# A change to a kernel

A Trainium2 kernel in raw Bass. Each change is traced through the code before it is run; then its result is given, and at the end why.

## The inputs

From the reference program:

~~~python
D_MODEL = 1024
BATCH = 1
SEQ = 256
DEPTH = 2
N_EVEN = (DEPTH + 1) // 2
N_ODD = DEPTH // 2
HEAD_DIM = 64
ATT_HEADS = D_MODEL // (2 * HEAD_DIM)
ATT_WIDTH = ATT_HEADS * HEAD_DIM
ROPE_DIM = HEAD_DIM // 4
ROPE_THETA = 500000.0
DILATED_BRANCHES = ((128, 1), (512, 4), (2048, 16))
ATT_BLOCK = 128
NEG_INF = -1e30
SSM_WIDTH = D_MODEL - ATT_WIDTH
SSM_GROUP = 16
SSM_GROUPS = SSM_WIDTH // SSM_GROUP
SSM_STATE = 64
EVEN_IN = 3 * ATT_WIDTH + SSM_WIDTH
LRU_WIDTH = D_MODEL
LRU_BLOCKS = 4
LRU_BLOCK_DIM = LRU_WIDTH // LRU_BLOCKS
CONV_WIDTH = 4
RG_C = 8.0
FFN_HIDDEN = -(-8 * D_MODEL // (3 * 256)) * 256
NORM_EPS = 1e-6
GRID_W = 64
ROPE_THETA_2 = 10000.0
Q_BLOCK = 128
EPS = 1e-6
N_MIXERS = 2
N_MEM = 256
MEM_HEADS = 4
MEM_HEAD_DIM = 128
MEM_W = MEM_HEADS * MEM_HEAD_DIM
MLA_HEADS = 8
MLA_Q_RANK = 384
MLA_KV_RANK = 256
MLA_NOPE = 128
MLA_ROPE = 64
MLA_V = 128
MLA_IN_W = MLA_Q_RANK + MLA_KV_RANK + MLA_ROPE
GQA_HEADS = 8
GQA_KV_HEADS = 2
GQA_HEAD_DIM = 128
def setup_inputs(seed=0):
    out = dict(first_inputs(seed))
    for name, value in second_inputs(seed + 1).items():
        if name != "x":
            out[name + "_2"] = value
    return out
def setup_inputs(seed=0):
    import zlib
    import numpy as np
    out = dict(_drawn_inputs(seed))
    spreads = {}
    factors = {'s5_a_re': 8.0,
     'rg_conv_b': 2.902,
     'rg_b_r': 8.0,
     'rg_b_i': 8.0,
     'mem_norm_2': 8.0,
     'norm_mix_2': 6.133,
     'memq_norm_2': 8.0,
     'memk_norm_2': 8.0,
     'mla_q_a_norm_2': 8.0,
     'mla_kv_a_norm_2': 8.0,
     'mla_q_norm_2': 8.0,
     'mla_k_norm_2': 8.0,
     'gqa_q_norm_2': 8.0,
     'gqa_k_norm_2': 8.0}
    for name, (base, spread) in spreads.items():
        noise = np.random.default_rng([zlib.crc32(name.encode()), seed]).standard_normal(out[name].shape)
        drawn = base * np.exp(spread * noise) if base else spread * noise
        out[name] = __import__('jax').numpy.asarray(drawn.astype(out[name].dtype))
    for name, factor in factors.items():
        out[name] = (out[name] * factor).astype(out[name].dtype)
    return out
~~~

## The kernel

This version passes the check below. Parts that the changes do not touch are left out, as marked.

~~~python
import numpy as np
import concourse.bass as bass
from concourse import mybir
from collections import namedtuple
from contextlib import ExitStack
F = 2816
CH = 2048
NR = 3
NW = 3
EV_OUT = (0, 2, 4, 6)
OUT0 = (0, 2, 8, 10, 4, 6)
def cut(name, lead, k0, nk, cols):
# ... lines 13 to 74 left out
def pack(inputs, order):
    out = np.zeros((len(order), 128, CH), np.float32)
# ... lines 77 to 133 left out
def rope_tables(dim):
    row = np.repeat(np.arange(4, dtype=np.float32), 64)
    col = np.tile(np.arange(64, dtype=np.float32), 4)
    ax = dim // 2
    inv = (np.float32(10000.0) ** (-np.arange(0, ax, 2, dtype=np.float32) / np.float32(ax))).astype(np.float32)
    cs, sn = [], []
    for pos in (row, col):
# ... lines 141 to 172 left out
SIGNALS = """w0 w1 w2 hi lo used
    c_c c_id c_x0 c_x1 c_p c_i c_t c_B c_C c_m c_S c_bc c_tb c_gr c_mem c_o0 c_o1
    fills half turn hthi htlo x yg sq var rs hi2 rowsq hsq
# ... lines 176 to 192 left out
def program(nc, A, PLAN, NCH):
    f32, f32r, i32 = mybir.dt.float32, mybir.dt.float32r, mybir.dt.int32
    ALU, ACT, AX = mybir.AluOpType, mybir.ActivationFunctionType, mybir.AxisListType
    MUL, ADD, SUB = ALU.mult, ALU.add, ALU.subtract
# ... lines 197 to 202 left out
    with top:
        S = Signals(*[top.enter_context(nc.semaphore("s_" + n)) for n in SIGNALS.split()])
# ... lines 205 to 208 left out
        HTh, HTl = sb("HTh", [128, 8, 256], f32r), sb("HTl", [128, 8, 256], f32r)
        with ExitStack() as sc:
# ... lines 211 to 213 left out
            CQ_, _ = sb("CQ", [128, 16, 32]), sb("YAlgap", [128, 512])
# ... lines 215 to 217 left out
        RAW = sb("RAW", [128, NR, CH])
        WH, WL = sb("WH", [128, NW, CH], f32r), sb("WL", [128, NW, CH], f32r)
# ... lines 220 to 226 left out
        PS = top.enter_context(nc.psum_tensor("PS", [128, 8, 512], f32))
        def col(name, i=0, n=1):
            return cst[:, COL[name] + i:COL[name] + i + n]
# ... lines 230 to 332 left out
        def mem_tile(i, k):
            if i:
                return HTh, HTl, k
# ... lines 336 to 342 left out
        def x_n(ed, t, half):
            return 4 * (ed - 1) + 2 * t + half + 1
        def turn_n(ed, t, j):
            return 4 * ed + 2 * t + j + 1
        def htlo_n(ed, t, k):
            return 16 * ed + 8 * t + k + 1
# ... lines 349 to 353 left out
            return dict(parts=[(QTn[:, h, :], KTn[:, h, :]), (QTp[:, h // 2, :], KPT[:, h % 2, :])],
                        v=[VV[:, kt, 128 * h:128 * h + 128] for kt in range(2)], banks=(6, 7), at=128 * (h % 4))
        HEADS2 = [mla_head(h) for h in range(4)]
        HEADS2 += [dict(parts=[(QMT[:, h, :], KM[0][:, h, :])], v=[VM[0][:, kt, 128 * h:128 * h + 128] for kt in range(2)],
                        banks=(4, 5), at=128 * h) for h in range(4)]
        HEADS2 += [mla_head(h) for h in range(4, 8)]
        HEADS3 = [dict(parts=[(QTg[:, h, :], KTg[:, h // 4, :])],
                       v=[Zg[2][:, kt, 256 + 128 * (h // 4):384 + 128 * (h // 4)] for kt in range(2)],
                       banks=((6, 7), (4, 5))[h // 4], at=128 * (h % 4)) for h in range(8)]
        HEADS3 += [dict(parts=[(QMg[:, h, :], KM[1][:, h, :])], v=[VM[1][:, kt, 128 * h:128 * h + 128] for kt in range(2)],
                        banks=(6, 7), at=128 * h) for h in range(4)]
        def pe(e):
            def mm3(out, ah, al, bh, bl, start, stop):
                e.matmul(out, ah, bh, start=start, stop=False)
                e.matmul(out, ah, bl, start=False, stop=False)
                return e.matmul(out, al, bh, start=False, stop=stop)
            def transp(out, src):
                p = src.shape[0]
                return e.transpose(out, src, ident[0:p, 0:p])
            def product(c, out, src, k, t, w, start, stop):
                hi, lo = src
                ts = slice(128 * t, 128 * t + 128)
                return mm3(out, hi[:, k, ts], lo[:, k, ts], WH[:, c % NW, w], WL[:, c % NW, w], start, stop)
            def four(b, src, jp, before=None):
                for j in range(2):
                    for t in range(2):
                        if before:
                            before(j, t)
                        o = j * 256 + t * 128
                        tk = transp(PS[:, b, o:o + 128], src[:, t, 128 * (2 * jp + j):128 * (2 * jp + j) + 128])
                return tk
            def turn(ed, t, halves=(0, 1)):
                for j in halves:
                    if ed:
                        e.wait_ge(S.x, x_n(ed, t, j))
                    for i in range(4):
                        k = 4 * j + i
                        tk = transp(PS[:, 4 + 2 * t + j, 128 * i:128 * i + 128], X[:, t, 128 * k:128 * k + 128])
# ... lines 392 to 399 stand in the diff
                return e.matmul(out, HTl[:, k, ts], WH[:, c % NW, w], start=False, stop=k == 7)
            def first_edge():
                for c in range(2):
                    for t in range(2):
                        for i in range(4):
                            k = 4 * c + i
                            if t == 0 and c == 0:
                                e.wait_ge(S.lo, i + 1)
                            elif t == 0 and i == 0:
                                e.wait_ge(S.lo1, 1)
                            elif t == 0 and i == 2:
                                e.wait_ge(S.lo, 5)
                            tk = edge_product(0, c, PS[:, t, :], t, k, slice(512 * i, 512 * i + 512))
                            if c == 0 and t == 0 and i == 0:
                                e.wait_ge(S.c_x1, 16)
                                turn(0, 1, (0,))
                            elif c == 0 and t == 1 and i == 0:
                                turn(0, 1, (1,))
                    tk.then_inc(S.used, 1)
            def edge_mm(cs, per, N, banks, ed):
                for t in range(2):
                    for k in range(8):
                        c, w = cs[k // per], slice((k % per) * N, (k % per + 1) * N)
                        if t == 0 and k % per == 0:
                            e.wait_ge(S.lo, c + 4)
                        tk = edge_product(ed, c, PS[:, banks[t], 0:N], t, k, w)
                        if t == 0 and k == WHEN[ed]:
                            turn(ed, 1, (0,))
                        elif t == 0 and k == WHEN[ed] + 1:
                            turn(ed, 1, (1,))
                        elif t and k % per == per - 1:
                            tk.then_inc(S.used, 1)
            def rows_mm(cs, per, nkt, N, src, banks, before=None, hook=None, off=0, keep=None, at=None):
                k = 0
                for ci, c in enumerate(cs):
                    e.wait_ge(S.lo, c + 4)
                    last = min(k + per, nkt) - 1
                    while k <= last:
                        for t in range(2):
                            if before:
                                before(k, t)
                            w = slice(off + (k % per) * N, off + (k % per + 1) * N)
                            hi, lo, kk = src(k) if callable(src) else (*src, k)
                            tk = product(c, PS[:, banks[t], 0:N], (hi, lo), kk, t, w, k == 0, k == nkt - 1)
                        if k == last:
                            tk.then_inc(keep or S.used, 1)
                        for fn in at[k] if at and k in at else ():
                            fn()
# ... lines 448 to 464 stand in the diff
                for ci, c in enumerate(cs[:-2]):
                    e.wait_ge(S.lo, c + 4)
                    before(ci)
                    for t in range(2):
                        for k in (2 * ci, 2 * ci + 1):
                            tk = both(c, k, t)
                    tk.then_inc(S.used, 1)
                    if ci == 0 and behind:
                        behind()
                for t in range(2):
                    for i in range(4):
                        c = cs[n - 2 + i // 2]
# ... lines 477 to 483 stand in the diff
                            tk.then_inc(S.used, 1)
            def ffn(f, ed):
                cs = PLAN[FFNS[f]]
                AN = FB[f][4]
                def fold(g):
                    b = 4 + g % 2
                    if g > 1:
                        e.wait_ge(S.ylo, fold_n(f, g - 2))
                    for t in range(2):
                        e.wait_ge(S.an, gt_n(f, g, t))
                        for j in range(2):
                            o = j * 256 + t * 128
                            tk = transp(PS[:, b, o:o + 128], AN[:, g % 2, t, 128 * j:128 * j + 128])
                    tk.then_inc(S.fold, 1)
                edge_mm(cs[0:2], 4, 512, FPAIRS[0], ed)
                for g in range(1, 11):
                    def freed(k, t):
                        if k == 0 and g > 2:
                            e.wait_ge(S.an, gt_n(f, g - 3, t))
                    rows_mm(cs[2 * g:2 * g + 2], 4, 8, 512, (HTh, HTl), FPAIRS[g % 3], freed)
                    fold(g - 1)
                wide_mm(cs[22:], ed + 1, lambda k: ydst(f, k), lambda ci: e.wait_ge(S.ylo, fold_n(f, ci)), lambda: fold(10))
            def b_turn():
                e.wait_ge(S.pd, PD["AB_"])
                for ri in range(2):
                    for q in range(4):
                        tk = transp(PS[:, 6 + ri, 128 * q:128 * q + 128], AB[:, ri, 4 * q:4 * q + 4, :].rearrange("p j c -> p (j c)"))
                tk.then_inc(S.bet, 1)
            def direct_terms():
                e.wait_ge(S.pd, PD["CF"])
                e.wait_ge(S.bbe, 2)
                for q in range(4):
                    for ri in range(2):
                        for j in range(4):
                            tk = e.matmul(PS[32 * j:32 * j + 32, 6, 32 * q:32 * q + 32], BS[:, ri, 4 * q + j, :], CFo[:, ri, 4 * q + j, :],
                                          start=q == 0 and ri == 0, stop=q == 3 and ri == 1)
                tk.then_inc(S.k0p, 1)
            def b_u(q):
                if q:
                    e.wait_ge(S.bread, q)
                for half in range(2):
                    if half:
                        e.wait_ge(S.bhalf, q + 1)
                    for par, B in enumerate((BBe, BB)):
                        for ri in range(2):
                            for j in (2 * half, 2 * half + 1):
                                rows, o = slice(32 * j, 32 * j + 32), 256 * half + 128 * ri
                                tk = e.matmul(PS[:, 4 + j % 2, o:o + 128], B[rows, ri, q, :], uT[rows, q, par:256:2],
                                              start=half == 0 and par == 0 and ri == 0, stop=half == 1 and par == 1 and ri == 1)
                    tk.then_inc(S.bu if half else S.bhalf, 1)
            def c_h(q):
# ... lines 535 to 540 left out
                for j in range(4):
                    rows = slice(32 * j, 32 * j + 32)
# ... lines 543 to 552 left out
            def glu():
# ... lines 554 to 556 left out
                for k in range(4):
                    for m in range(4):
                        w = slice(512 * k + 128 * m, 512 * k + 128 * m + 128)
                        tk = mm3(PS[:, 4 + m // 2, 256 * (m % 2):256 * (m % 2) + 256], WH[:, c % NW, w], WL[:, c % NW, w],
                                 YAh[:, 8 + k, :], YAl[:, 8 + k, :], k == 0 and m % 2 == 0, k == 3 and m % 2 == 1)
                tk.then_inc(S.used, 1)
            def attention0():
                def products(h):
                    b, pr = h % 2, slice(64 * (h % 2), 64 * (h % 2) + 64)
# ... lines 566 to 679 left out
            HT = (HTh, HTl)
            e.wait_ge(S.c_id, 16)
            e.wait_ge(S.c_x0, 16)
            turn(0, 0)
# ... lines 684 to 726 left out
            wide_mm(PLAN["ev_out"], 1, lambda k: (YAh, YAl, EV_OUT[k // 2] + k % 2), ev_ready, ev_behind)
# ... lines 728 to 736 left out
            def gates(i, bks, free):
# ... lines 738 to 740 left out
                for n in range(4):
                    free(n)
                    for j in range(2):
                        for k in range(2):
                            o = 512 * n + 256 * k + 128 * j
                            tk = mm3(PS[:, bks[n], 256 * j:256 * j + 256], WH[:, c % NW, o:o + 128], WL[:, c % NW, o:o + 128],
# ... lines 747 to 776 left out
            wide_mm(PLAN["od_out"], 3, lambda k: (YAh, YAl, k), out_ready, lambda: od_turn(3))
# ... lines 778 to 866 left out
            wide_mm(PLAN["out0"], 5, lambda k: (YAh, YAl, OUT0[k // 2] + k % 2), lambda ci: e.wait_ge(S.ol, 3 + ci), lambda: finish2(8))
# ... lines 868 to 885 left out
            def pvfree3(h):
                if h == 0:
                    e.wait_ge(S.z, ZEV["g1"] + 2)
                elif h == 4:
                    e.wait_ge(S.gout, GT["g3"] + 2)
            products3, attend3, finish3 = attention_ahead(20, HEADS3, P3, PT3, Y3, ready3, fill3, pvfree3)
            edge_mm(PLAN["gqa0"], 4, 512, (0, 1), 6)
            rows_mm(PLAN["gqa2"], 4, 8, 512, HT, (2, 3))
            rows_mm(PLAN["gqa1"], 4, 8, 512, HT, (6, 7), at={3: [lambda: gain_turn(Zg[0], "g0", (4, 5))]})
            rows_mm(PLAN["gqa3"], 4, 8, 512, HT, (4, 5), g3_free,
                    at={1: [lambda: gain_turn(Zg[2], "g2", (2, 3), k_ready3, 2)], 5: [lambda: products3(0)], 6: [lambda: products3(1)]})
            attend3()
            wide_mm(PLAN["out1"], 7, lambda k: (YAh, YAl, k), lambda ci: e.wait_ge(S.ol, 9 + ci), lambda: finish3(8))
            ffn(3, 7)
        def act(e):
            n_split = [1]
            def split_hi(c, w=slice(0, CH)):
                e.activation(WH[:, c % NW, w], RAW[:, c % NR, w], ACT.Copy).then_inc(S.hi, 1)
            def feed(c, ed=0):
                while n_split[0] <= min(c + NW, NCH - 1):
                    n = n_split[0]
                    e.wait_ge((S.w0, S.w1, S.w2)[n % NR], 16 * ((n - 1) // NR + 1))
                    if n >= NW:
                        e.wait_ge(S.used, n - NW + 1)
                    if ed:
                        e.activation(WH[:, n % NW, 0:1024], RAW[:, n % NR, 0:1024], ACT.Copy).then_inc(S.hi2, 1)
                        split_hi(n, slice(1024, CH))
                    else:
                        split_hi(n)
                    n_split[0] = n + 1
            def copy(out, src, scale=1.0):
                return e.activation(out, src, ACT.Copy, scale=scale)
            GAINS = (("norm_mix_pre", 0), ("norm_ffn_pre", 0), ("norm_mix_pre", 8), ("norm_ffn_pre", 8),
                     ("norm_mix_2", 0), ("norm_ffn_2", 0), ("norm_mix_2", 8), ("norm_ffn_2", 8))
            def turn(ed, t, then=None):
                name, gi = GAINS[ed]
                ts = slice(128 * t, 128 * t + 128)
                for j in range(2):
# ... lines 924 to 931 stand in the diff
                return e.activation(out, src, ACT.Square, scale=n ** -0.5, accum_out=total)
            def row_squares(ed):
                for t in range(2):
                    if t:
                        e.wait_ge(S.rowsq, 2 * ed + 1)
                    squares(JK[:, :], X[:, t, :], 1024, st[:, 2 + t:3 + t]).then_inc(S.rowsq, 1)
            def post_squares(ed, t):
                if ed == 3 and t == 0:
                    e.wait_ge(S.hsum, HSUM["memk0"])
                if t:
                    e.wait_ge(S.sq, 2 * (ed - 1) + 1)
                squares(JK[:, :].rearrange("p (a b) -> p a b", a=2), PS[:, 2 * t:2 * t + 2, :], 1024, st[:, t:t + 1]).then_inc(S.sq, 1)
            def edge_mm(cs, ed):
                turn(ed, 1)
                feed(cs[0] - 1)
                row_squares(ed)
                feed(cs[0])
            def rows_mm(cs, hook=None, last=True):
                for ci, c in enumerate(cs):
                    if last or ci < len(cs) - 1:
                        feed(c)
                    if hook:
                        hook(ci)
            def wide_mm(cs, ed, behind=None, after=()):
                post = 1 <= ed <= 4
                for ci, c in enumerate(cs[:-2]):
                    if ci == 0 and behind:
                        behind()
                    feed(c)
                    if ci < len(after):
                        after[ci]()
                if post:
                    e.wait_ge(S.half, ed)
                    post_squares(ed, 0)
                feed(cs[-2], ed if ed < 8 else 0)
                def second(j):
                    if post and j == 0:
                        e.wait_ge(S.used, cs[-1] + 1)
                        post_squares(ed, 1)
                if ed < 8:
                    turn(ed, 0, second)
            def ffn(f, ed, beside=None):
# ... lines 974 to 984 left out
                def fold(g):
                    hi, lo, j = ydst(f, 2 * g)
                    e.wait_ge(S.fold, fold_n(f, g))
                    copy(hi[:, j:j + 2, :], pair(4 + g % 2), 0.5).then_inc(S.yhi, 1)
# ... lines 989 to 997 left out
                wide_mm(cs[22:], ed + 1, lambda: fold(10))
# ... lines 999 to 1008 left out
            def evac(banks, dst, sem, n=512, scaled=True):
                for t in range(2):
                    copy(dst[:, t, 0:n], PS[:, banks[t], 0:n], st[:, 2 + t:3 + t] if scaled else 1.0).then_inc(sem, 1)
            def gain_turn(name, dst, gain, bks, tiles=4):
                for jp in range(tiles // 2):
                    e.wait_ge(S.gturn, GT[name] + jp + 1)
                    copy(dst(2 * jp), pair(bks[jp]), gain).then_inc(S.gout, 1)
            def mem_hi(i):
                for j in range(4):
                    e.wait_ge(S.mt, 4 * i + j + 1)
                    for k in (2 * j, 2 * j + 1):
                        hi, _, kk = mem_tile(i, k)
                        tk = copy(hi[:, kk, :], PS[:, MEM_BANKS[i][j], 256 * (k % 2):256 * (k % 2) + 256], col("mem_norm_2", k))
# ... lines 1022 to 1027 left out
            def mem_k(i, bks, kz):
                for t in range(2):
                    copy(kz[:, t, :], PS[:, bks[t], :], st[:, 16 + t:17 + t]).then_inc(S.kz, 1)
            def mem_v(i, bks):
                for t in range(2):
                    copy(VM[i][:, t, :], PS[:, bks[t], :], st[:, 16 + t:17 + t]).then_inc(S.vm, 1)
# ... lines 1034 to 1037 left out
            copy(st[:, 62:64], mh[:, 0:2])
            e.wait_ge(S.c_c, 16)
            e.activation(DT, col("s5_log_dt", 0, 16), ACT.Exp).then_inc(S.pa, 1)
            e.wait_ge(S.pd, PD["R"])
            e.activation(R, R, ACT.Exp).then_inc(S.pa, 1)
            def first_split(i):
                e.wait_ge((S.w0a, S.w0b, S.w0c, S.w0d)[i], 16)
                split_hi(0, slice(512 * i, 512 * i + 512))
            turn(0, 0, lambda j: first_split(j))
            first_split(2)
            first_split(3)
            def second_split(j):
                if j == 0:
                    e.wait_ge(S.w1, 16)
                    e.activation(WH[:, 1, 0:1024], RAW[:, 1, 0:1024], ACT.Copy).then_inc(S.hi1, 1)
                    split_hi(1, slice(1024, CH))
                    n_split[0] = 2
            turn(0, 1, second_split)
            def angles(q):
# ... lines 1057 to 1062 left out
                for j in range(4):
                    tk = copy(C[:, JJ[j], :], tt[:, 0:256:2], PH[:, 4 * q + j:4 * q + j + 1])
# ... lines 1065 to 1079 left out
            def gelu():
# ... lines 1081 to 1083 left out
                copy(YAh[:, 8:12, :], yq[:, :, :]).then_inc(S.gh, 1)
            def pairs(n, dst, banks, scale=1.0):
                for jp in range(2):
                    e.wait_ge(S.uq, 2 * n + jp + 1)
                    copy(dst[:, 2 * jp:2 * jp + 2, :], pair(banks[jp]), scale).then_inc(S.pairs, 1)
# ... lines 1089 to 1121 left out
            for ri in range(2):
                copy(BBe[:, ri, :, :], PS[:, 6 + ri, :].rearrange("p (q s) -> p q s", q=4)).then_inc(S.bbe, 1)
# ... lines 1124 to 1132 left out
            copy(K0[:, :, :], PS[:, 6, 0:128].rearrange("p (q o) -> p q o", q=4)).then_inc(S.k0, 1)
# ... lines 1134 to 1151 left out
            def attn_out(n, b, i0):
                e.wait_ge(S.ytp, n)
                copy(YAh[:, i0:i0 + 2, :], pair(b)).then_inc(S.oh, 1)
            def attention0():
                for h in range(10):
# ... lines 1157 to 1164 left out
                    if 0 <= h - 1 < 8:
# ... lines 1166 to 1169 left out
                        copy(dst[:, 0:256], src[:, 0:256])
                        copy(dst[:, 384:512], src[:, 384:512]).then_inc(S.pta, 1)
# ... lines 1172 to 1175 left out
            def gated():
# ... lines 1177 to 1181 left out
                copy(YAh[:, 4:8, :], T0[:, :, :]).then_inc(S.glua, 1)
            attention0()
            wide_mm(PLAN["ev_out"], 1, lambda: attn_out(2, 7, 2), (gated,))
            def decay_rates(g):
                if g == 1:
                    e.activation(L(0), col("rg_lam", 0, 8), ACT.Abs).then_inc(S.lama, 1)
# ... lines 1188 to 1191 left out
            def od_evac(g, pr):
                for t in range(2):
                    copy(ZN[:, g % 2, t, :], PS[:, pr[t], :], st[:, 2 + t:3 + t]).then_inc(S.zo, 1)
            def od_turn(g):
                for jp in range(2):
                    i0 = (4 * g + 2 * jp) % 8
                    e.wait_ge(S.zt, 2 * g + jp + 1)
                    if g < 2:
                        copy(XB[:, i0:i0 + 2, 3:259], pair(4 + jp))
                        for i in range(2):
                            tk = e.activation(XC[:, i0 + i, :], pair(4 + jp)[:, i, :], ACT.Identity,
                                              bias=col("rg_conv_b", i0 + i), scale=col("rg_conv_w", 24 + i0 + i))
# ... lines 1204 to 1206 left out
            def conv_parts(g):
                e.wait_ge(S.conv, g + 1)
                copy(YAh[:, 4 * g:4 * g + 4, :], XC[:, 4 * g:4 * g + 4, :]).then_inc(S.cph, 1)
            def gates_tanh(i, bks, ns):
                for n in ns:
# ... lines 1212 to 1215 left out
                    hb, gi = 2 * i + n // 2, n % 2
                    for j in range(2):
                        tk = e.activation((TR, TI)[gi][:, 2 * hb + j, :], PS[:, bks[n], 256 * j:256 * j + 256], ACT.Tanh,
                                          bias=L(gi)[:, 2 * hb + j:2 * hb + j + 1], scale=0.5)
# ... lines 1220 to 1228 left out
            def gates_square(i):
                al = slice(4 * i, 4 * i + 4)
# ... lines 1231 to 1233 left out
            def gates_root(i):
                al = slice(4 * i, 4 * i + 4)
                e.wait_ge(S.b2, i + 1)
                e.activation(HS[:, al, :], HS[:, al, :], ACT.Sqrt, scale=0.25).then_inc(S.b3, 1)
            def gates_out(ns):
                for n in ns:
                    e.wait_ge(S.b8, n + 1)
                    copy(YAh[:, 2 * n:2 * n + 2, :], HS[:, 2 * n:2 * n + 2, :]).then_inc(S.b9, 1)
# ... lines 1242 to 1282 left out
            gain_turn("memk0", lambda j: KM[0][:, j:j + 2, :], col("memk_norm_2", 0), (4, 5))
# ... lines 1284 to 1295 left out
            wide_mm(PLAN["od_out"], 3, last_heads)
            ffn(1, 3)
            def c_turn(n, ks, b):
                e.wait_ge(S.ct, n)
                for i, k in enumerate(ks):
                    gain = col("mla_q_a_norm_2", k) if k < 3 else col("mla_kv_a_norm_2", k - 3)
                    tk = copy(CTh[:, k, :], PS[:, b, 256 * i:256 * i + 256], gain)
# ... lines 1303 to 1327 left out
            def fill2(h):
# ... lines 1329 to 1334 left out
                elif h == 5:
                    gain_turn("kt1", lambda j: KTn[:, 4 + j:6 + j, :], col("mla_kn"), (4, 5))
# ... lines 1337 to 1357 left out
            copy(KPT[0:64, 0, :], PS[0:64, 7, 0:256])
            copy(KPT[64:128, 1, :], PS[64:128, 7, 0:256]).then_inc(S.kpt, 1)
# ... lines 1360 to 1379 left out
            gain_turn("kt0", lambda j: KTn[:, j:j + 2, :], col("mla_kn"), (6, 7))
# ... lines 1381 to 1391 left out
            gain_turn("memk1", lambda j: KM[1][:, j:j + 2, :], col("memk_norm_2", 1), (0, 1))
# ... lines 1393 to 1401 left out
            wide_mm(PLAN["out0"], 5, lambda: attn_group(8, HEADS2, 2, 4))
            ffn(2, 5)
            edge_mm(PLAN["gqa0"], 6)
            e.wait_ge(S.rs, RSTD["row6"])
            z_evac("g0", PLAN["gqa0"][1], (0, 1), Zg[0], scaled=True)
            feed(PLAN["gqa0"][1])
            head_norm("g0", two(Zg[0]), 4, 128, "g0")
            feed(PLAN["gqa2"][0])
            z_evac("g2", PLAN["gqa2"][1], (2, 3), Zg[2], scaled=True)
            e.wait_ge(S.hsq, HSQ["g0"] + 8)
            head_norm("g2", two(Zg[2], 0, 256), 2, 128, "g2")
            feed(PLAN["gqa2"][1])
            e.wait_ge(S.gq, 2)
            gain_turn("g0", lambda j: QTg[:, j:j + 2, :], gqg[:, 1:2], (4, 5))
            feed(PLAN["gqa1"][0])
            z_evac("g1", PLAN["gqa1"][1], (6, 7), Zg[1], scaled=True)
            e.wait_ge(S.hsq, HSQ["g2"] + 4)
            head_norm("g1", two(Zg[1]), 4, 128, "g1")
            gain_turn("g2", lambda j: KTg[:, :, :], 1.0, (2, 3), 2)
            feed(PLAN["gqa1"][1])
            feed(PLAN["gqa3"][0])
            def fill3(h):
                if h == 1:
                    z_evac("g3", PLAN["gqa3"][1], (4, 5), Zg[3], scaled=True)
                elif h == 2:
                    gain_turn("g1", lambda j: QTg[:, 4 + j:6 + j, :], gqg[:, 1:2], (4, 5))
                    e.wait_ge(S.hsq, HSQ["g1"] + 8)
                    head_norm("g3", two(Zg[3]), 4, 128, "g3")
                elif h == 5:
                    gain_turn("g3", lambda j: QMg[:, j:j + 2, :], gqg[:, 0:1], (4, 5))
                elif h == 7:
                    feed(PLAN["gqa3"][1])
            attention_ahead(20, HEADS3, P3, M3, den3, fill3, (0, 4))
            wide_mm(PLAN["out1"], 7, lambda: attn_group(20, HEADS3, 2, 8))
            ffn(3, 7)
            for t in range(2):
                e.wait_ge(S.x, x_n(8, t, 1))
                e.dma_start(A["out"][128 * t:128 * t + 128, 512:1024], X[:, t, 512:1024]).then_inc(S.c_o1, 16)
            e.wait_ge(S.c_o1, 32)
        def dve(e):
            n_split = [1]
# ... lines 1443 to 1456 stand in the diff
                    return e.tensor_tensor(out, src, hi.bitcast(f32), SUB)
                return e.scalar_tensor_tensor(out, src, gain, hi.bitcast(f32), MUL, SUB)
            GAINS = (("norm_mix_pre", 0), ("norm_ffn_pre", 0), ("norm_mix_pre", 8), ("norm_ffn_pre", 8),
                     ("norm_mix_2", 0), ("norm_ffn_2", 0), ("norm_mix_2", 8), ("norm_ffn_2", 8))
            def turn(ed, t, then=None):
# ... lines 1462 to 1468 stand in the diff
                    if then:
                        then(j)
            def add(ed, t):
                for hf in range(2):
                    x = X[:, t, 512 * hf:512 * hf + 512]
                    e.tensor_tensor(x, PS[:, 2 * t + hf, :], x, ADD).then_inc(S.x, 1)
            def post_gain(ed, t):
                e.wait_ge(S.sq, 2 * (ed - 1) + t + 1)
                for hf in range(2):
                    cs = slice(512 * hf, 512 * hf + 512)
                    e.tensor_tensor(YG[:, t, cs], PS[:, 2 * t + hf, :], BC[:, cs], MUL).then_inc(S.yg, 1)
            def post_add(ed, t):
                e.wait_ge(S.rs, RSTD[f"p{ed}{t}"])
                for hf in range(2):
                    x = X[:, t, 512 * hf:512 * hf + 512]
                    e.wait_ge(S.yg, 4 * (ed - 1) + 2 * t + hf + 1)
                    e.scalar_tensor_tensor(x, YG[:, t, 512 * hf:512 * hf + 512], st[:, t:t + 1], x, MUL, ADD).then_inc(S.x, 1)
            def edge_mm(cs, ed):
                turn(ed, 1)
                feed(cs[0] - 1)
                feed(cs[0])
            def rows_mm(cs, hook=None):
                for ci, c in enumerate(cs):
                    feed(c)
                    if hook:
                        hook(ci)
            def wide_mm(cs, ed, behind=None, after=()):
                for ci, c in enumerate(cs[:-2]):
                    if ci == 0 and behind:
                        behind()
                    feed(c)
                    if ci < len(after):
                        after[ci]()
                if ed <= 4:
# ... lines 1503 to 1519 stand in the diff
                def gate(g):
                    p = FPAIRS[g % 3]
                    for t in range(2):
                        e.wait_ge(S.th, gt_n(f, g, t))
                        e.scalar_tensor_tensor(SG[:, g % 2, t, :], TH[:, g % 2, t, :], 1.0, PS[:, p[t], 0:256], ADD, MUL).then_inc(S.sg, 1)
                        if g > 1 and t == 0:
                            e.wait_ge(S.fold, fold_n(f, g - 2))
                        e.wait_ge(S.sg, gt_n(f, g, t))
                        e.scalar_tensor_tensor(AN[:, g % 2, t, :], PS[:, p[t], 256:512], st[:, 6 + t:7 + t], SG[:, g % 2, t, :],
                                               MUL, MUL).then_inc(S.an, 1)
                def fold(g):
                    hi, lo, j = ydst(f, 2 * g)
                    e.wait_ge(S.yhi, fold_n(f, g))
                    rest(lo[:, j:j + 2, :], pair(4 + g % 2), hi[:, j:j + 2, :], 0.5).then_inc(S.ylo, 1)
                edge_mm(cs[0:2], ed)
                e.wait_ge(S.rs, RSTD[f"row{ed}"])
                e.tensor_tensor(st[:, 6:8], st[:, 2:4], st[:, 2:4], MUL)
                e.tensor_scalar(st[:, 4:6], st[:, 2:4], 0.5, None, MUL).then_inc(S.rsx, 1)
                gate(0)
                for g in range(1, 11):
                    feed(cs[2 * g])
                    feed(cs[2 * g + 1])
                    fold(g - 1)
                    gate(g)
                    if beside:
                        beside(g)
                wide_mm(cs[22:], ed + 1, lambda: fold(10))
            def mem_lo(i):
                for j in range(4):
                    e.wait_ge(S.mhi, 4 * i + j + 1)
                    for k in (2 * j, 2 * j + 1):
                        hi, lo, kk = mem_tile(i, k)
                        rest(lo[:, kk, :], PS[:, MEM_BANKS[i][j], 256 * (k % 2):256 * (k % 2) + 256], hi[:, kk, :],
                             col("mem_norm_2", k)).then_inc(S.mlo, 1)
            def scaled(name, zs, nh, d):
                e.wait_ge(S.rs, RSTD[name])
                for n, z in enumerate(zs):
# ... lines 1557 to 1563 left out
            def reduce_2pi(x, n):
# ... lines 1565 to 1567 left out
                e.tensor_scalar(n, n, MAGIC, None, SUB).then_inc(S.pd, pd.up())
# ... lines 1569 to 1573 left out
            def first_split(i):
                e.wait_ge(S.hi, i + 1)
                split_lo(0, slice(512 * i, 512 * i + 512))
            pd = Tally()
            e.wait_ge(S.pa, PA["DT"])
            e.tensor_tensor(R, col("s5_a_re", 0, 16), DT, MUL).then_inc(S.pd, pd.up())
            e.tensor_tensor(THE, col("s5_a_im", 0, 16), DT, MUL).then_inc(S.pd, pd.up())
# ... lines 1581 to 1584 left out
            AR, AI = col("s5_a_re", 0, 16), col("s5_a_im", 0, 16)
            e.tensor_tensor(N1, AR, AR, MUL).then_inc(S.pd, pd.up())
            e.tensor_tensor(N2, AI, AI, MUL).then_inc(S.pd, pd.up())
            turn(0, 0, first_split)
            first_split(2)
            first_split(3)
            def second_split(j):
                if j == 0:
                    e.wait_ge(S.hi1, 1)
                    e.tensor_tensor(WL[:, 1, 0:1024], RAW[:, 1, 0:1024], WH[:, 1, 0:1024].bitcast(f32), SUB).then_inc(S.lo1, 1)
                    e.wait_ge(S.hi, 5)
                    split_lo(1, slice(1024, CH))
                    n_split[0] = 2
            turn(0, 1, second_split)
# ... lines 1599 to 1612 left out
            def late_b():
# ... lines 1614 to 1618 left out
                e.tensor_tensor(AB[:, 0, :, :], AB[:, 0, :, :], CT_[:, 1, :, :], SUB).then_inc(S.pd, pd.up())
                e.tensor_tensor(AB[:, 1, :, :], AB[:, 1, :, :], CT_[:, 0, :, :], ADD).then_inc(S.pd, pd.up())
            def factor():
# ... lines 1622 to 1632 left out
                e.tensor_tensor(FI, N1, N2, SUB).then_inc(S.pd, pd.up())
                e.wait_ge(S.pd, PD["v"])
                e.tensor_tensor(FI, FI, DEN, MUL).then_inc(S.pd, pd.up())
            def late_c(then):
# ... lines 1637 to 1642 left out
                e.tensor_tensor(CFo[:, 0, :, :], CFo[:, 0, :, :], CT_[:, 1, :, :], SUB).then_inc(S.pd, pd.up())
                e.scalar_tensor_tensor(CFo[:, 1, :, :], CFo[:, 1, :, :], -1.0, CT_[:, 0, :, :], MUL, SUB).then_inc(S.pd, pd.up())
            def table(q):
# ... lines 1646 to 1649 left out
                e.scalar_tensor_tensor(TN[:, :, :], Sn, MAGIC, C, SUB, SUB).then_inc(S.nr, 1)
# ... lines 1651 to 1653 left out
            def skip(q):
                two = lambda a: a.rearrange("p (t two) -> p two t", two=2)
                e.wait_ge(S.ch, q + 1)
                e.scalar_tensor_tensor(two(yq[:, q, :]), two(uT[:, q, :]), col("s5_d", q),
                                       PS[:, 7, 0:256].rearrange("p (two t) -> p two t", two=2), MUL, ADD).then_inc(S.ssm, 1)
            def rotate(q, then=None):
# ... lines 1660 to 1673 left out
                for r in range(2):
                    e.tensor_tensor(Gq[:, r, :, :], Gq[:, r, :, :], T2[:, 1 - r, :, :], SUB).then_inc(S.dv, dv.up())
# ... lines 1676 to 1725 left out
            def attention0():
# ... lines 1727 to 1736 left out
                for h in range(9):
# ... lines 1738 to 1747 left out
                    if h == 6:
                        divide(0, slice(0, 4), Y0, den0, (6, 6), (0, 256), 256, 64, 8, 4, 0)
                    elif h == 7:
                        attn_lo(1, 7, 0)
                divide(1, slice(4, 8), Y0, den0, (6, 6), (0, 256), 256, 64, 16, 8, 1)
# ... lines 1753 to 1762 left out
            wide_mm(PLAN["ev_out"], 1, lambda: attn_lo(2, 7, 2), (gated,))
# ... lines 1764 to 1778 left out
            def decay_rates(g):
# ... lines 1780 to 1787 left out
                elif g == 7:
# ... lines 1789 to 1791 left out
                    e.tensor_scalar(L(4), col("rg_lam", 0, 8), -1.0, 0.0, MUL, ALU.max).then_inc(S.dv, dv.up())
                    e.wait_ge(S.dv, dv.n)
                    e.scalar_tensor_tensor(L(3), L(3), 2.0, L(4), MUL, ADD).then_inc(S.dv, dv.up())
                elif g == 8:
# ... lines 1796 to 1798 left out
                    e.tensor_scalar(L(0), col("rg_b_r", 0, 8), 0.5, None, MUL)
                    e.tensor_scalar(L(1), col("rg_b_i", 0, 8), 0.5, None, MUL).then_inc(S.lamd, 1)
            ffn(0, 1, decay_rates)
            def conv(i):
# ... lines 1803 to 1805 left out
                for w in range(3):
                    for j in (2 * i, 2 * i + 1):
                        if w:
                            e.wait_ge(S.dv, dv.n - 1)
                        tk = e.scalar_tensor_tensor(XC[:, j, :], XB[:, j, w:w + 256], col("rg_conv_w", 8 * w + j), XC[:, j, :], MUL, ADD)
# ... lines 1811 to 1817 left out
            def gates_in(i):
                al = slice(4 * i, 4 * i + 4)
                e.wait_ge(S.tg, 4 * i + 4)
                e.scalar_tensor_tensor(TI[:, al, :], TI[:, al, :], 1.0, XC[:, al, :], ADD, MUL).then_inc(S.b4, 1)
            def gates_root(i):
                al = slice(4 * i, 4 * i + 4)
# ... lines 1824 to 1826 left out
            def gates_scan(ns):
                flat = lambda a, hs: a[:, hs, :].rearrange("p a b -> p (a b)")
                for n in ns:
                    hs = slice(2 * n, 2 * n + 2)
# ... lines 1831 to 1835 left out
            def gates_out(ns):
                for n in ns:
                    hs = slice(2 * n, 2 * n + 2)
# ... lines 1839 to 1841 left out
            def gates_lo(ns):
                for n in ns:
                    hs = slice(2 * n, 2 * n + 2)
# ... lines 1845 to 1882 left out
            wide_mm(PLAN["od_out"], 3, last_heads)
            ffn(1, 3)
            def c_lo(n, ks, b):
                e.wait_ge(S.cth, n)
                for i, k in enumerate(ks):
                    gain = col("mla_q_a_norm_2", k) if k < 3 else col("mla_kv_a_norm_2", k - 3)
# ... lines 1889 to 1930 left out
            def attention_ahead(base, heads, M, den, PT, Y, fill, at):
# ... lines 1932 to 1935 left out
                def group_divide(g):
                    n0 = 2 + 2 * ((base - 8) // 4 + g)
                    divide(0, slice(4 * g, 4 * g + 4), Y, den, heads[4 * g]["banks"], (0, 0), 512, 128, 2 * (base + 4 * g + 4),
# ... lines 1939 to 1968 left out
            e.tensor_scalar(gq[:, 0:1], col("mla_qn"), sc_mla, None, MUL)
            e.tensor_scalar(gq[:, 1:2], col("memq_norm_2", 0), sc_mem, None, MUL).then_inc(S.gq, 1)
# ... lines 1971 to 2012 left out
            wide_mm(PLAN["out0"], 5, last2)
            ffn(2, 5)
            e.tensor_scalar(gqg[:, 0:1], col("memq_norm_2", 1), sc_mem, None, MUL)
# ... lines 2016 to 2045 left out
            wide_mm(PLAN["out1"], 7, last3)
            ffn(3, 7)
        def pool(e):
# ... lines 2049 to 2087 left out
            e.tensor_scalar(angn[:, :, :], angn[:, :, :], MAGIC, None, SUB).then_inc(S.pg, 1)
            for cc, before, made in ((C1, "b2", "m1"), (C2, "a1", "m2"), (C3, "a2", "m3")):
                e.wait_ge(S.pg, PG[before])
# ... lines 2091 to 2106 left out
            e.tensor_tensor(CFe[:, 1, :, :], CFe[:, 1, :, :], CQ_[:, :, :], SUB).then_inc(S.pp, 1)
            ropes = Tally()
            e.wait_ge(S.pa, PA["rope"])
            for n, Z in enumerate((Qn, Kn)):
                for t in range(2):
# ... lines 2112 to 2122 left out
                    e.tensor_tensor(zv[:, :, 0:8], RA[:, :, 0:8], RB[:, :, 8:16], SUB).then_inc(S.ropes, ropes.up())
# ... lines 2124 to 2175 left out
        def sync(e):
            def weights(c):
                if c >= NR:
                    e.wait_ge(S.lo, c + 1)
                e.dma_start(RAW[:, c % NR, :], A["w"][c]).then_inc((S.w0, S.w1, S.w2)[c % NR], 16)
            e.dma_start(X[:, 0, :], A["x"][0:128, :]).then_inc(S.c_x0, 16)
            e.dma_start(ident[:, :], A["tab"][:, 0:128]).then_inc(S.c_id, 16)
            e.dma_start(RAW[:, 0, 0:512], A["w"][0, :, 0:512]).then_inc(S.w0a, 16)
            e.dma_start(RAW[:, 0, 512:1024], A["w"][0, :, 512:1024]).then_inc(S.w0b, 16)
            e.dma_start(RAW[:, 0, 1024:1536], A["w"][0, :, 1024:1536]).then_inc(S.w0c, 16)
            e.dma_start(RAW[:, 0, 1536:2048], A["w"][0, :, 1536:2048]).then_inc(S.w0d, 16)
# ... lines 2187 to 2194 left out
            for c in range(NR, NCH):
# ... lines 2196 to 2241 left out
~~~

## The check

Each version is built for the chip and then run in the instruction-level simulator with its race detector on. The run must end, and the outputs must be finite and agree with the reference within bounds. A version can fail by a data race, a semaphore race, a deadlock, NaN or inf, wrong values, a read of memory that it has not written, or a refusal by the build. The simulator fills memory that was never written with NaN and refuses most reads of bytes that still belong to an earlier tile.

## Change 1, to the kernel above

~~~diff
--- before.py
+++ after.py
@@ -392,8 +392,7 @@
                     tk.then_inc(S.turn, 1)
             def edge_product(ed, c, out, t, k, w):
                 ts = slice(128 * t, 128 * t + 128)
-                if k % 4 == 0:
-                    e.wait_ge(S.hthi, turn_n(ed, t, k // 4))
+                e.wait_ge(S.hthi, htlo_n(ed, t, k))
                 e.matmul(out, HTh[:, k, ts], WH[:, c % NW, w], start=k == 0, stop=False)
                 e.matmul(out, HTh[:, k, ts], WL[:, c % NW, w], start=False, stop=False)
                 e.wait_ge(S.htlo, htlo_n(ed, t, k))
@@ -448,17 +447,11 @@
                         k += 1
                     if hook:
                         hook(ci)
-            def wide_mm(cs, ed, src_of, before, behind=None, free0=None):
+            def wide_mm(cs, ed, src_of, before, behind=None):
                 n = len(cs)
-                def next_turn():
-                    if free0:
-                        free0()
-                    turn(ed, 0)
-                def both(c, k, t, between=None):
+                def both(c, k, t):
                     hi, lo, j = src_of(k)
                     for half in range(2):
-                        if half and between:
-                            between()
                         o = (k % 2) * 1024 + half * 512
                         tk = product(c, PS[:, 2 * t + half, :], (hi, lo), j, t, slice(o, o + 512), k == 0, k == 2 * n - 1)
                     return tk
@@ -477,7 +470,9 @@
                         if t == 0 and i % 2 == 0:
                             e.wait_ge(S.lo, c + 4)
                             before(n - 2 + i // 2)
-                        tk = both(c, 2 * n - 4 + i, t, next_turn if t == 1 and i == 3 and ed < 8 else None)
+                        if t == 1 and i == 3 and ed < 8:
+                            turn(ed, 0)
+                        tk = both(c, 2 * n - 4 + i, t)
                         if t == 0 and i == 3:
                             tk.then_inc(S.half, 1)
                         if t == 1 and i % 2:
@@ -924,8 +919,7 @@
                     e.wait_ge(S.turn, turn_n(ed, t, j))
                     for i in range(4):
                         k = 4 * j + i
-                        tk = copy(HTh[:, k, ts], PS[:, 4 + 2 * t + j, 128 * i:128 * i + 128], col(name, gi + k))
-                    tk.then_inc(S.hthi, 1)
+                        copy(HTh[:, k, ts], PS[:, 4 + 2 * t + j, 128 * i:128 * i + 128], col(name, gi + k)).then_inc(S.hthi, 1)
                     if then:
                         then(j)
             def squares(out, src, n, total):
@@ -1443,14 +1437,20 @@
             dv = Tally()
             def split_lo(c, w=slice(0, CH)):
                 e.tensor_tensor(WL[:, c % NW, w], RAW[:, c % NR, w], WH[:, c % NW, w].bitcast(f32), SUB).then_inc(S.lo, 1)
-            def feed(c, ed=0):
+            def feed(c):
                 while n_split[0] <= min(c + NW, NCH - 1):
                     n = n_split[0]
-                    if ed:
-                        e.wait_ge(S.hi2, ed)
-                        e.tensor_tensor(WL[:, n % NW, 0:1024], RAW[:, n % NR, 0:1024], WH[:, n % NW, 0:1024].bitcast(f32), SUB)
                     e.wait_ge(S.hi, n + 4)
-                    split_lo(n, slice(1024, CH) if ed else slice(0, CH))
+                    split_lo(n)
+                    n_split[0] = n + 1
+            def feed_half(ed, h):
+                n = n_split[0]
+                if h == 0:
+                    e.wait_ge(S.hi2, ed)
+                    e.tensor_tensor(WL[:, n % NW, 0:1024], RAW[:, n % NR, 0:1024], WH[:, n % NW, 0:1024].bitcast(f32), SUB)
+                else:
+                    e.wait_ge(S.hi, n + 4)
+                    split_lo(n, slice(1024, CH))
                     n_split[0] = n + 1
             def rest(out, src, hi, gain=None):
                 if gain is None:
@@ -1462,7 +1462,7 @@
                 name, gi = GAINS[ed]
                 ts = slice(128 * t, 128 * t + 128)
                 for j in range(2):
-                    e.wait_ge(S.hthi, turn_n(ed, t, j))
+                    e.wait_ge(S.hthi, htlo_n(ed, t, 4 * j + 3))
                     for i in range(4):
                         k = 4 * j + i
                         rest(HTl[:, k, ts], PS[:, 4 + 2 * t + j, 128 * i:128 * i + 128], HTh[:, k, ts], col(name, gi + k)).then_inc(S.htlo, 1)
@@ -1503,17 +1503,20 @@
                     e.wait_ge(S.c_bc, 16 * ed)
                     post_gain(ed, 0)
                     post_add(ed, 0)
-                    feed(cs[-2], ed)
+                    feed_half(ed, 0)
                     turn(ed, 0, lambda j: post_gain(ed, 1) if j == 0 else None)
                     post_add(ed, 1)
+                    feed_half(ed, 1)
                     return
                 e.wait_ge(S.half, ed)
                 add(ed, 0)
                 if ed < 8:
-                    feed(cs[-2], ed)
+                    feed_half(ed, 0)
                     turn(ed, 0)
                 e.wait_ge(S.used, cs[-1] + 1)
                 add(ed, 1)
+                if ed < 8:
+                    feed_half(ed, 1)
             def ffn(f, ed, beside=None):
                 cs = PLAN[FFNS[f]]
                 TH, SG, AN = FB[f][2:]
~~~

### Trace

**Step 1. The hunks in order.**
- PE `edge_product`: the wait on `S.hthi` moves from one per four k at `turn_n` to every k at `htlo_n`.
- PE `wide_mm`: `free0`, `next_turn` and `between` go. `turn(ed, 0)` (banks 4, 5) now stands before both halves of the last product (t=1, i=3) instead of between them.
- ACT `turn`: each of the four copies into `HTh` increments `S.hthi`, so 16 per edge instead of 4.
- DVE `feed` loses its `ed` branch. `feed_half(ed, h)` splits it: h=0 writes `WL[.., 0:1024]`, h=1 writes 1024:2048, increments `S.lo` and advances `n_split`.
- DVE `turn` waits for `htlo_n(ed, t, 4*j+3)` on `S.hthi`.
- DVE `wide_mm`: the upper half moves behind `post_add(ed, 1)` or `add(ed, 1)`.

**Step 2. The new count on `S.hthi`.** ACT walks turn(ed,0), then turn(ed,1), each with k = 0..7.
- Edge 0: t=0 gives 1..8, t=1 gives 9..16. `htlo_n(0,0,0)` = 1 and `htlo_n(0,1,7)` = 16.
- Edge 3, t=1, k=4: 48+8+5 = 61, the thirteenth copy after 48.
- Edge 7, t=1, k=7: 112+8+8 = 128.

Values agree with the increments. All come from one engine, whose queue is strict FIFO, and each sits on the producing copy, so a met value means copies up to k are complete. Other waits on `S.hthi` could stand in left-out lines. None is printed, and the verdict does not rest on one.

**Step 3. Does PE now read `HTh` too early?** For k=0 it needs hthi 1, that is copy 0 complete, and it reads only `HTh[:, 0, ts]`. For k=1 it needs 2. The third matmul still waits for `S.htlo` at `htlo_n(ed,t,k)`, and DVE writes that after its own wait. Each read is covered by its own wait.

**Step 4. Could PE, ACT and DVE meet in a PSUM bank?** DVE reads bank 4+2t+j after 4j+3, so all four ACT reads of that bank are complete before DVE enters it. At edge 1, t=0, j=0 it waits for 20 = 16+4; at j=1 for 24. ACT has then left that bank.

PE may now start edge matmuls while ACT still reads bank 4+2t. The printed edge outputs are banks 0/1 (`first_edge`, `gqa0`). For `FPAIRS[0]` the definition is left out. Folds use 4 and 5 while the pairs are live, and the earlier code already ran these edge matmuls while DVE read the turned bank. Banks 6 and 7 are written by turn(ed,1) in mid-edge. The earlier start therefore adds no bank contact that the printed lines reveal.

**Step 5. The moved PE turn.** Was a wait lost with `free0`? The calls are ev_out, od_out, out0, out1 and the one in `ffn`. Each passes at most five positional arguments, and the fifth is `behind`; `free0` was always None. No keyword remains to fail.

Is bank 4 or 5 free half a product earlier? In `ffn`, n = 11, and `before(10)` waits for `fold_n(f, 10)` on `S.ylo` at t=0, i=2, ahead of both positions. No wait stood between half 0 and half 1. In the other calls `before(n-1)` also comes at t=0, i=2. The transposes need x_n(ed,0,j), which comes after `S.half`, set at t=0, i=3. That is already issued by PE, so there is no cycle.

Does ACT overwrite `HTh` while the last product reads it? The old order also left half 1 of source 2n-1 behind the turn, and that product reads the columns of t=1, while ACT's turn(ed,0) writes only those of t=0. For the out calls the source is `YAh`/`YAl`. The accumulation in bank 2 now has transposes into banks 4 and 5 before it; these are other zero regions and their first_mm clears do not reach bank 2.

**Step 6. `feed_half` arithmetic.** After `feed(cs[-3])`, `n_split` = cs[-3]+4 = cs[-2]+3 for consecutive chunks. The old loop made one trip, n = cs[-2]+3. `feed_half(ed,0)` takes the same n, and nothing between the halves feeds: the callback in `turn` is only `post_gain`. `feed_half(ed,1)` waits for `S.hi` at n+4, the value ACT's `split_hi(n, upper)` makes, and sets n_split = cs[-2]+4. The clamp by NCH-1 does not bite for ed < 8, because `ffn(3, 7)` follows edge 7. At ed = 8 both calls are guarded. `S.hi2` rises once per edge, so `hi2 >= ed` is right. Operands are the same shapes as before.

**Step 7. Is `WL` slot n%3 free, and is its lower half ready at `S.lo`?** ACT waits for used = n-2 = cs[-2]+1 before writing `WH`; that increment comes at t=1, i=1, after the last read of chunk cs[-2]. DVE follows through hi2 and hi. `S.lo` rises on the upper half, later in the same strict FIFO queue than the lower half. RAW chunk n+3 waits for lo = n+4, exactly that increment, so RAW is not overwritten between the halves.

**Step 8. Deadlock from the late `S.lo`.** Take ed = 5. DVE: add(5,0), lower half, turn(5,0), wait used cs[-1]+1, add(5,1), upper half. PE reaches used cs[-1]+1 after x_n(5,0,·) and its matmuls, with no need of chunk n = cs[-1]+2. ACT's turn has no wait on lo.

For ed = 1: DVE in turn(1,0) j=0 calls post_gain(1,1), waiting for sq = 2. ACT gives it from `second(0)` after used cs[-1]+1, again without chunk n. Then j=1 needs hthi 24, copied after `second`. `post_add(1,1)` needs `RSTD["p11"]`, whose producer is left out; its printed input is the square sum just made.

On the PE edge, chunk cs'[0] was fed by feed(cs[-3]). Chunk cs'[1] waits for the upper half, after add(ed,1), which needs no edge product. Even with `WHEN[ed]` at 4 or more, turn(ed,1) finds X already added. ACT's next feed, n+1, needs RAW from lo of cs[-1], long since given. No loop closes.

**Step 9. Neighbours on DVE.** post_add(ed,1) keeps its waits on `S.yg` and `S.rs`. The half splits read RAW and `WH`, which no neighbouring DVE instruction writes. `add(ed,1)` still waits for PE to finish banks 2 and 3.

**Step 10. Weighing.** No fault follows from the printed lines. The riskiest new access is PE's read of `HTh[:, k, ts]` one copy after it is made, closed by `e.wait_ge(S.hthi, htlo_n(ed, t, k))` against the per-copy increment. The remaining doubt is an unseen wait on `S.hthi` with the old count. The forecast is a pass.

Verdict before the run: it passes the check (chance of passing: 88 in 100).

### Result

The version passed the check. It also gave the right result on a Trainium2 chip.

## Why change 1 passed

A near version failed with a data race:

~~~text
PsumBankConflict: PSUM bank conflict (core 0): DVE READ(PS) and the earlier Activation READ(PS) both use PSUM bank 4, partitions 0-31, and nothing orders them: the earlier instruction is Activation instruction #10 and engine DVE is only synchronized with Activation instructions through #7.
Prior Instruction I-698 : ACT Activation out=[dt.float32r@HTh_set+768:[[2048, 128], [1, 128]]] in=[dt.float32@PS_set+2432:[[4096, 128], [1, 128]], 0, dt.float32@cst_set+3:[[199, 128], [1, 1]], 0] func=ActivationFunctionType.Copy  update:S[s_hthi]++1
[cut]
~~~

From that version to this one (the hunks that bear on the fault; 5 others are left out):

~~~diff
--- before.py
+++ after.py
@@ -1467,7 +1463,7 @@
                 ts = slice(128 * t, 128 * t + 128)
                 for j in range(2):
+                    e.wait_ge(S.hthi, htlo_n(ed, t, 4 * j + 3))
                     for i in range(4):
                         k = 4 * j + i
-                        e.wait_ge(S.hthi, htlo_n(ed, t, k))
                         rest(HTl[:, k, ts], PS[:, 4 + 2 * t + j, 128 * i:128 * i + 128], HTh[:, k, ts], col(name, gi + k)).then_inc(S.htlo, 1)
                     if then:
~~~

The delicate place is DVE's read of a turned bank while ACT is still copying out of it. `S.hthi` now rises after every copy, and the four copies for one `j` share bank 4 + 2t + j. `e.wait_ge(S.hthi, htlo_n(ed, t, 4 * j + 3))` holds DVE's four reads until all four ACT reads are complete. For edge 0, t = 0, j = 0 the value is 4.

The near version waited inside the loop with `htlo_n(ed, t, k)`, so DVE's k = 0 read needed only 1. Its message fits: the ACT access is at PS+2432, which is 4 × 512 + 384, bank 4 and i = 3, and writes `HTh_set+768`, k = 3. That is ACT #10, while DVE is synchronized through #7, likely the k = 0 copy, three earlier. The DVE read itself is not printed; k = 0 is likely.

The rule is in the message and in the Trainium skill's PSUM page: two engines may not use one bank and quadrant at once, reads against reads included. Different columns do not help.

PE may start early, because it reads `HTh` in SBUF and waits per copy. The late upper half of the weight split is safe too: only `split_lo` raises `S.lo`, and PE reaches `used` = cs[-1] + 1 without the chunk being split.

The trace in hindsight. The forecast was right. Step 4 decided it: it asked whether the engines meet in a bank and closed the DVE and ACT pair with the wait at 4j + 3; its edge 1 values 20 and 24 recount correctly.

Step 5 is false in "No wait stood between half 0 and half 1": the old `between` called `next_turn`, whose `turn(ed, 0)` runs `e.wait_ge(S.x, x_n(ed, t, j))` for ed 1 to 7. No bank-freeing wait stood there, so its conclusion holds.

Step 10 ranked PE's `HTh` read first, although the near version broke at DVE's bank read. The pass settles the doubts over unseen `S.hthi` waits, the left-out `FPAIRS` and `ydst`, and the producer of `RSTD["p11"]`, for the simulator; the chip run gave the right result.

To carry over. When a semaphore is changed from one increment per PSUM bank to one per slice, check that a second engine reading that bank still waits for the bank's last slice, even if both engines only read; a reader of the SBUF copy may wait per slice.
